# A change to a kernel

A Trainium2 kernel in raw Bass. Each change is traced through the code before it is run; then its result is given, and at the end why.

## The inputs

From the reference program:

~~~python
D_MODEL = 1024
BATCH = 1
SEQ = 128
DEPTH = 4
DEC_BATCH = 1
DEC_SEQ = 128
PAST_LEN = 128
GRID_W = 64
N_MIXERS = 4
N_LAYERS_FOURIER = (DEPTH + 3) // 4
N_LAYERS_NA = (DEPTH + 2) // 4
N_LAYERS_GMLP = (DEPTH + 1) // 4
N_LAYERS_SSD = DEPTH // 4
N_MOD = 6
EPS = 1e-6
NEG_INF = -1e30
FNET_GROUPS = 8
FNET_GROUP_DIM = D_MODEL // FNET_GROUPS
NA_HEADS = 16
NA_HEAD_DIM = D_MODEL // NA_HEADS
NA_WIN_ROWS_MAX = 8
NA_WIN_COLS = 16
NA_COL_BLOCK = 16
NA_COL_BAND = NA_COL_BLOCK + NA_WIN_COLS
CTX_Q_BLOCK = 128
GMLP_CHUNK = 128
GMLP_DFF = 2 * D_MODEL
GMLP_GROUPS = 8
GMLP_GROUP_DIM = GMLP_DFF // GMLP_GROUPS
SSD_D_INNER = 2 * D_MODEL
SSD_HEAD_DIM = 64
SSD_HEADS = SSD_D_INNER // SSD_HEAD_DIM
SSD_GROUPS = 8
SSD_STATE = 128
SSD_CONV = 4
SSD_CHUNK = 128
SSD_CONV_DIM = SSD_D_INNER + 2 * SSD_GROUPS * SSD_STATE
SSD_PROJ = SSD_D_INNER + SSD_CONV_DIM + 2 * SSD_HEADS
MOE_GROUPS = 4
MOE_EXPERTS_PER_GROUP = 4
MOE_EXPERTS = MOE_GROUPS * MOE_EXPERTS_PER_GROUP
~~~

The reference program's inputs, by name, type and shape:

~~~text
x_prompt: float32 [1, 128, 1024]
x_sample: float32 [1, 128, 1024]
cache_k: float32 [1, 1, 16, 128, 64]
cache_v: float32 [1, 1, 16, 128, 64]
state_ssm_fwd: float32 [1, 1, 32, 64, 128]
state_ssm_bwd: float32 [1, 1, 32, 64, 128]
c: float32 [1, 1024]
c_ctx: float32 [1024]
ada_w: float32 [4, 1024, 6144]
ada_b: float32 [4, 6144]
norm1_g: float32 [4, 1024]
norm2_g: float32 [4, 1024]
final_g: float32 [1024]
fnet_w_o: float32 [1, 1024, 1024]
na_w_qkv: float32 [1, 1024, 3072]
na_w_o: float32 [1, 1024, 1024]
na_rpb: float32 [1, 16, 15, 31]
gmlp_w_in: float32 [1, 1024, 4096]
gmlp_g_v: float32 [1, 2048]
gmlp_w_s: float32 [1, 8, 128, 128]
gmlp_b_s: float32 [1, 8, 128]
gmlp_w_out: float32 [1, 2048, 1024]
ssd_w_in: float32 [1, 1024, 6208]
ssd_conv_w: float32 [1, 4, 4096]
ssd_conv_b: float32 [1, 4096]
ssd_a_log: float32 [1, 2, 32]
ssd_dt_bias: float32 [1, 2, 32]
ssd_d_skip: float32 [1, 32]
ssd_g_norm: float32 [1, 2048]
ssd_w_out: float32 [1, 2048, 1024]
moe_w_gr: float32 [4, 1024, 4]
moe_b_gr: float32 [4, 4]
moe_w_er: float32 [4, 1024, 16]
moe_b_er: float32 [4, 16]
moe_w_gate: float32 [4, 16, 1024, 512]
moe_w_up: float32 [4, 16, 1024, 512]
moe_w_down: float32 [4, 16, 512, 1024]
~~~

## The kernel

This version passes the check below. Parts that the changes do not touch are left out, as marked.

~~~python
import numpy as np
import concourse.bass as bass
from concourse import mybir
from contextlib import ExitStack
FP32 = mybir.dt.float32
ALU = mybir.AluOpType
ACT = mybir.ActivationFunctionType
AX = mybir.AxisListType
P = 128
D = 1024
DC = D // P
S = 2
T = S * P
# ... lines 14 to 16 left out
SLOT_COLS = 512
NMOD = 6
HEADS = 16
HD = 64
# ... lines 21 to 25 left out
SG = 8
HPG = 4
SH = 32
# ... lines 29 to 35 stand in the diff
ROUNDS = 3
ROUND_COLS = NMOD * D // ROUNDS
QUARTERS = 4
# ... lines 39 to 72 left out
def build(nc, a, o):
    ctx = ExitStack()
    with ctx:
        def sb(name, shape):
            return ctx.enter_context(nc.sbuf_tensor(name, shape, FP32))
        def sem(name):
            return ctx.enter_context(nc.semaphore(name))
# ... lines 80 to 83 left out
        gate = sb("gate", [P, 2, S, D])
# ... lines 85 to 89 left out
        adarow = sb("adarow", [P, SLOT_COLS])
# ... lines 91 to 96 left out
        stat = sb("stat", [P, 32])
        outtmp = sb("outtmp", [P, 2, SLOT_COLS])
# ... lines 99 to 145 left out
        bs = carve(9216, SG, P)
        gt = carve(10240, 2, T)
        xbcT = carve(0, 32, T)
        zs = carve(8192, S, 2 * D)
        segs = carve(12288, 4, 512)
        ttri = carve(14336, 2, 512)
        yfix = carve(15360, 1, 256)
        xtok = acc[:, 0, :].rearrange("p (u n) -> p u n", u=2)
        cbm = outtmp[:, 1, :].rearrange("p (u n) -> p u n", u=4)
        dtx = acc[:, 1, :].rearrange("p (u n) -> p u n", u=4)
        dtxw = xn[:, 0, :].rearrange("p (u n) -> p u n", u=4)
        stout = gate[:, 1, 0, :].rearrange("p (u n) -> p u n", u=2)
        ttri2 = gate[:, 1, 1, :].rearrange("p (d n) -> p d n", d=2)
        offs = outtmp[:, 0:1, :]
# ... lines 160 to 168 stand in the diff
            v = ps[i][:, :int(np.prod(shape))]
            if len(shape) == 2:
                v = v.rearrange("p (a b) -> p a b", a=shape[0])
            elif len(shape) == 3:
                v = v.rearrange("p (a b c) -> p a b c", a=shape[0], b=shape[1])
            return v
        def vec(name):
            n, w = VEC_AT[name]
            return vecs[:, n:n + w]
        def mat(name):
            return mats[:, MAT_AT[name], :]
        def slot(k):
            return ring[:, k % RING, :].rearrange("p (c n) -> p c n", c=DC)
        spill_w = [gate[:, 0, :, :].rearrange("p s n -> p (s n)"), acc[:, :, :].rearrange("p s n -> p (s n)")]
# ... lines 183 to 195 left out
        turn_mm, mod_ready = sem("turn_mm"), sem("mod_ready")
# ... lines 197 to 214 left out
        dve_chain, pool_chain = sem("dve_chain"), sem("pool_chain")
# ... lines 216 to 222 left out
        sp_mm, sp_ev = sem("spatial_mm"), sem("gated_ready")
        x_mm, x_b, x_cv, x_act = sem("xbc_mm"), sem("xbc_tap"), sem("xbc_conv"), sem("xbc_ready")
        dt_exp, dt_ln = sem("dt_exp"), sem("dt_ln")
# ... lines 226 to 241 stand in the diff
        def block_of(w, rows0, cols):
            return w[rows0:rows0 + D, cols].rearrange("(c p) n -> p c n", p=P)
        ctx.enter_context(nc.allow_non_contiguous_dma("small constants, weight blocks by rows"))
        block = ctx.enter_context(nc.Block())
        @block.sync
        def _(sp):
            def load(k, dst, src):
                if k >= RING:
                    sp.wait_ge(slot_done, k - RING + 1)
                sp.dma_start(dst, src).then_inc(full[k % RING], 16)
            def dense_of(n, w):
                kind, j = w[0], int(w[1:]) if w != "DT" else 0
                if kind == "O":
                    if n == 0:
                        return block_of(a["fnet_w_o"][0], 0, slice(j * SLOT_COLS, (j + 1) * SLOT_COLS))
# ... lines 257 to 260 left out
                src, j = {"Q": (a["na_w_qkv"], j), "I": (a["gmlp_w_in"], j), "X": (a["ssd_w_in"], 4 + j), "Z": (a["ssd_w_in"], j)}[kind]
                return block_of(src[0], 0, slice(j * SLOT_COLS, (j + 1) * SLOT_COLS))
            for k, (n, w) in enumerate(LOADS):
# ... lines 264 to 269 left out
                elif w[0] == "A":
                    la, r, q = (int(x) for x in w[1:].split("."))
                    rows = a["ada_w"][la].rearrange("(c p) n -> p c n", p=P)
                    load(k, slot_rows(k), rows[:, 2 * q:2 * q + 2, r * ROUND_COLS:(r + 1) * ROUND_COLS])
                else:
                    x, h = (int(v) for v in w[1:].split("."))
                    c = 2 if w[0] == "D" else 4
                    rows = a[{"G": "moe_w_gate", "U": "moe_w_up", "D": "moe_w_down"}[w[0]]][l].rearrange("e (p c) n -> p e c n", p=P)
                    load(k, slot_pair(k, c), rows[:, 2 * x:2 * x + 2, c * h:c * h + c, :])
                if w == f"D{SPILL_AT - 1}.1":
                    sp.wait_ge(ov_known, n + 1)
                    flag = sp.value_load(ovi[0:1, 0:1], min_val=0, max_val=1)
                    with sp.If(flag > 0):
                        sp.wait_ge(v_go, 1 * n + 1)
                        with sp.Fori(0, E) as e:
                            for q, wn in enumerate(("moe_w_gate", "moe_w_up", "moe_w_down")):
# ... lines 286 to 289 left out
                                rows = a[wn][l].rearrange("e (c p) n -> e p c n", p=P)[bass.ds(e, 1)]
                                for h in range(2):
                                    c = 4 if q < 2 else 2
                                    dst = spill_w[h].rearrange("p (c n) -> p c n", c=c)
                                    src = rows[:, :, c * h:c * h + c, :].rearrange("o p c n -> p (o c) n")
                                    sp.dma_start(dst, src).then_inc(v_w, 16)
# ... lines 296 to 298 left out
        def _(pool):
# ... lines 300 to 306 left out
            pool.dma_start(rbias[:, :, 0:EG], a["moe_b_gr"].partition_broadcast(P)).then_inc(consts_in, 16)
            pool.dma_start(rbias[:, :, EG:NR], a["moe_b_er"].partition_broadcast(P)).then_inc(consts_in, 16)
            for j in range(EG):
                pool.memset(first[:, j:j + 1], float(EG - j)).then_inc(pool_chain, 1)
            for n, l in enumerate(LAYERS):
# ... lines 312 to 325 left out
                if l == 2:
                    pool.dma_start(wsT, a["wsT"]).then_inc(small_in[2], 16)
                    pool.dma_start(bs, a["gmlp_b_s"][0].partition_broadcast(P)).then_inc(small_in[2], 16)
                if l == 3:
# ... lines 330 to 347 stand in the diff
                            pool.dma_start(h0[:, g % 2, :].rearrange("p (d n) -> p d n", d=2),
                                           a["h0T"][:, :, g * 256:(g + 1) * 256]).then_inc(h0_in[g % 2], 16)
                        if 2 <= u <= SG + 1:
                            pool.wait_ge(off_ev, u - 1)
                            for d, name in enumerate(("new_state_ssm_fwd", "new_state_ssm_bwd")):
# ... lines 353 to 358 stand in the diff
                pool.wait_ge(fin_ready, s + 1)
                pool.dma_start(o["y_prompt" if s == 0 else "y_sample"][0], xn[:, s, :]).then_inc(fin_out, 16)
            pool.wait_ge(fin_out, 16 * S)
            if 1 in LAYERS:
                pool.wait_ge(kv_out, 32)
            if 3 in LAYERS:
                for e in range(2):
                    pool.wait_ge(st_out[e], 32 * SG // 2)
        @block.tensor
        def _(pe):
            def arrive(k):
                pe.wait_ge(full[k % RING], 16 * (k // RING + 1))
            def dense_chan(k, m, dst, src=at, nk=DC):
                for c in range(nk):
                    last = nc.tensor.matmul(dst, slot(k)[:, c, m * P:(m + 1) * P], src[:, c, :],
                                            start=(c == 0), stop=(c == nk - 1))
                return last
            def dense_tok(k, s, dst, src=at, c0=0, nk=DC, start=True, stop=True, cols=SLOT_COLS, wc0=0):
                for c in range(nk):
# ... lines 378 to 383 stand in the diff
                    for kk in range(halves):
# ... lines 385 to 390 stand in the diff
                        last.then_inc(slot_done, 1)
            def ada_slot(n, w):
                l, r, q = (int(x) for x in w[1:].split("."))
# ... lines 394 to 411 left out
            def ada_turned(l, r):
# ... lines 413 to 421 left out
                last.then_inc(turn_mm, 1)
            def gate_rows(n, which):
                pe.wait_ge(ada_ev, 3 * n + which + 2)
                for s in range(S):
                    for h in range(2):
                        g = 2 * which + h
                        rows = slice(64 * which, 64 * which + 64)
                        nc.tensor.matmul(ps[gate_bank(s, h)][:, :], mats[rows, MAT_AT["ident"], 32 * g + s:32 * g + s + 1].to_broadcast([64, P]),
                                         gaterow[rows, :], start=True, stop=True).then_inc(gate_mm, 1)
# ... lines 431 to 449 left out
                last = nc.tensor.transpose(bank(5, 2, P)[0:96, hh, :], vecs[:, at0:at0 + 96], mat("ident"))
# ... lines 451 to 453 left out
            for n, l in enumerate(LAYERS):
# ... lines 455 to 461 left out
                if l == 0:
# ... lines 463 to 471 left out
                    def fourier_cols(u):
# ... lines 473 to 475 left out
                        for gi in range(2):
                            dst = bank(2 + u % 2, 2, P)[:, gi, :]
                            src = f1[:, u % 2, :].rearrange("p (g x c) -> p g x c", g=2, x=2)
# ... lines 479 to 499 left out
                elif l == 1:
# ... lines 501 to 530 left out
                            last = nc.tensor.transpose(bank(4 + h, 4, P)[:, c, :], kT[:, 4 * h + c, 0:P], mat("ident"))
# ... lines 532 to 556 left out
                    def weighted_values(u):
# ... lines 558 to 564 left out
                        for hh in range(2):
                            cols = slice((2 * j + hh) * HD, (2 * j + hh + 1) * HD)
# ... lines 567 to 571 left out
                    U = S * DC
# ... lines 573 to 581 left out
                elif l == 2:
# ... lines 583 to 616 left out
                    pe.wait_ge(sp_ev, SG)
                    pe.wait_ge(mod_ready, 3 * (n + 2))
                    out_proj(n, uT, 2)
                else:
# ... lines 621 to 636 left out
                    for s in range(S):
                        last = dense_tok(k, s, ps[4][:, s * 64:(s + 1) * 64], cols=64)
                    last.then_inc(slot_done, 1)
                    k_z = AT[n, "Z0"]
                    def z_half(j, s, half, dst):
                        last = dense_tok(k_z + j, s, dst, c0=half * DC // 2, wc0=half * DC // 2, nk=DC // 2,
# ... lines 643 to 645 left out
                    arrive(k_z)
                    for s in range(S):
                        pe.wait_ge(x_cv, 13 + s)
# ... lines 649 to 663 stand in the diff
                        if u:
                            pe.wait_ge(xt_ev, u)
                        nc.tensor.transpose(ps[0][:, 0:P], xbcT[:, 2 * g, tok], mat("ident"))
                        nc.tensor.transpose(ps[0][:, P:2 * P], xbcT[:, 2 * g + 1, tok], mat("ident"))
# ... lines 668 to 687 stand in the diff
                        for h in range(HPG):
                            for d in range(2):
                                last = nc.tensor.matmul(ps[3][:, h * HD:(h + 1) * HD], segs[:, t + d, h * P:(h + 1) * P],
                                                        dtx[:, t + d, h * HD:(h + 1) * HD], start=(d == 0), stop=(d == 1))
                        if s == 0:
                            for d in range(2):
                                for hp in range(2):
                                    last = nc.tensor.matmul(bank(4, 4, P)[:, 2 * d + hp, :], dtxw[:, t + d, hp * P:(hp + 1) * P],
                                                            xtok[:, u % 2, 2 * P:3 * P], start=True, stop=True)
                        else:
# ... lines 698 to 714 stand in the diff
                        if 1 <= i <= 12:
                            e = (i - 1) // 2
                            s, j = divmod(e, 3)
                            if i % 2:
                                arrive(k_z + j + 1)
# ... lines 720 to 733 stand in the diff
                    pe.wait_ge(h_ready, 8 * n + 4)
                    gate_rows(n, 1)
                pe.wait_ge(at_act, S * (2 * n + 2))
# ... lines 737 to 748 left out
                            last = nc.tensor.transpose(bank(2 * s + h, 4, P)[:, c, :], at[:, 4 * h + c, s * P:(s + 1) * P], mat("ident"))
                        last.then_inc(tok_mm, 1)
                pe.wait_ge(sel_ready, n + 1)
                nc.tensor.matmul(bank(5, S + 1, E)[:, 0, :], mat("t_lt"), sel16[:, 0, :], start=True, stop=True)
                nc.tensor.matmul(bank(5, S + 1, E)[:, 1, :], mat("t_lt"), sel16[:, 1, :], start=True, stop=False)
                nc.tensor.matmul(bank(5, S + 1, E)[:, 1, :], mat("ones"), sel16[:, 0, :], start=False, stop=True)
                nc.tensor.matmul(bank(5, S + 1, E)[:, 2, :], mat("ones"), sel16[:, 0, :], start=True, stop=False)
                nc.tensor.matmul(bank(5, S + 1, E)[:, 2, :], mat("ones"), sel16[:, 1, :], start=False, stop=True).then_inc(pos_mm, 1)
                def gather(g):
                    G = EG * n + g
# ... lines 759 to 776 left out
                            last = nc.tensor.transpose(bank(3, 2, S, P)[:, pl, s, :], onehot_w[:, s, pl * P:(pl + 1) * P], mat("ident"))
                    last.then_inc(gt_mm, 1)
                def pair_rows(x, w, b):
                    for h in range(2):
                        k = AT[n, f"{w}{x}.{h}"]
                        arrive(k)
                        for c in range(4):
                            for e in range(2):
                                rows = xg[:, x // 2 % 2, 4 * h + c, (x % 2) * P + e * CAP:(x % 2) * P + (e + 1) * CAP]
# ... lines 786 to 799 left out
                        last = nc.tensor.transpose(bank(2, 4, P)[:, c, :], actv[:, 0, c * P:(c + 1) * P], mat("ident"))
# ... lines 801 to 814 left out
                def scatter(g):
                    G = EG * n + g
# ... lines 817 to 852 left out
                                last = nc.tensor.transpose(bank(2, 4, P)[:, c, :], actv[:, 0, c * P:(c + 1) * P], mat("ident"))
# ... lines 854 to 896 left out
        def _(act):
# ... lines 898 to 934 left out
            def norm_scaled(n, which):
                t = 2 * n + which
                act.wait_ge(gsc_ready, 2 * n + which + 1)
                for s in range(S):
                    act.wait_ge(tr_mm, 4 * t + 2 * s + 1)
                    for c in range(4):
                        last = A(at[:, c, s * P:(s + 1) * P], bank(2 * s, 4, P)[:, c, :], ACT.Identity,
                                 scale=gscs[n % 2][:, which, c, s:s + 1], bias=modts[n % 2][:, 3 * which * DC + c, s:s + 1])
                    last.then_inc(at_act, 1)
            for n, l in enumerate(LAYERS):
# ... lines 945 to 954 left out
                elif l == 1:
# ... lines 956 to 971 left out
                    U = S * DC
# ... lines 973 to 989 left out
                elif l == 2:
# ... lines 991 to 1008 left out
                    for s in range(S):
                        A(acc[:, :, :].rearrange("p a b -> p (a b)"), vg[:, s, :], ACT.Square,
                          accum_out=stat[:, 6 + s:7 + s]).then_inc(vsq, 1)
                        act.wait_ge(vsq, s + 1)
                    for s in range(S):
                        act.wait_ge(vvar, s + 1)
                        A(stat[:, 10 + s:11 + s], stat[:, 8 + s:9 + s], ACT.Sqrt).then_inc(vrstd, 1)
                else:
                    cw, cb = vec("conv_w"), vec("conv_b")
                    for u in range(17):
                        if u < 16:
# ... lines 1020 to 1024 left out
                            for m in range(2):
                                c = 2 * u + m
                                last = A(xbcT[:, c, :], bank(u % 4, 2, T)[:, m, :], ACT.Identity,
                                         scale=cw[:, 64 + c:65 + c], bias=cb[:, c:c + 1])
# ... lines 1029 to 1031 left out
                        if u:
                            act.wait_ge(x_cv, u)
                            A(xbcT[:, 2 * u - 2:2 * u, :], xbcT[:, 2 * u - 2:2 * u, :], ACT.Silu).then_inc(x_act, 1)
# ... lines 1035 to 1037 left out
                    A(dtw[:, 2, :], dtw[:, 1, :], ACT.Exp).then_inc(dt_exp, 1)
                    act.wait_ge(dt_abs, 2)
                    A(dtw[:, 4, :], dtw[:, 3, :], ACT.Ln).then_inc(dt_ln, 1)
                    def gate_z(j, s, src):
# ... lines 1042 to 1045 left out
                        A(zs[:, s, j * 512:(j + 1) * 512], src, ACT.Silu).then_inc(z_ev, 1)
                    for s in range(S):
                        gate_z(0, s, ps[s][:, :])
                    gn = vec("gn")
                    def y_square(s):
                        act.wait_ge(y_done, SG * (s + 1))
                        if s:
                            act.wait_ge(ysq, 1)
                        A(at[:, :, :].rearrange("p a b -> p (a b)"), zs[:, s, :], ACT.Square,
                          accum_out=stat[:, 12 + s:13 + s]).then_inc(ysq, 1)
# ... lines 1056 to 1068 stand in the diff
                            act.wait_ge(xt_mm, i + 1)
                            if i >= 2:
                                act.wait_ge(yg_mm, i - 1)
                                act.wait_ge(y_done, i - 1)
                            A(xtok[:, i % 2, :], ps[0][:, :], ACT.Copy).then_inc(xt_ev, 1)
                            for d in range(2):
                                act.wait_ge(seg_ready, 2 * i + d + 1)
                                A(segs[:, 2 * (i % 2) + d, :], segs[:, 2 * (i % 2) + d, :], ACT.Exp).then_inc(dec_ready, 1)
                        if 1 <= i <= SG:
                            act.wait_ge(yg_mm, i)
                            if i > 2:
                                act.wait_ge(st_out[(i - 1) % 2], 32 * ((i - 1) // 2))
                            A(stout[:, (i - 1) % 2, :], ps[4][:, :], ACT.Copy).then_inc(off_ev, 1)
                        if i in range(2, 13, 2):
                            e = i // 2 - 1
                            gate_z(e % 3 + 1, e // 3, ps[6 + e % 2][:, :])
                        if i == 13:
# ... lines 1086 to 1100 stand in the diff
                if n == 0:
                    ada_evicted(0, 2)
                    gates(0, 1)
# ... lines 1104 to 1109 left out
                for s in range(S):
                    for h in range(2):
                        act.wait_ge(tok_mm, 4 * n + 2 * s + h + 1)
                        A(xn[:, s, :].rearrange("p (c q) -> p q c", c=DC)[:, h * 64:(h + 1) * 64, :],
                          ps[2 * s + h].rearrange("p (q c) -> p q c", c=DC), ACT.Copy).then_inc(tok_ev, 1)
                def gathered(g):
                    G = EG * n + g
                    for t in range(4):
                        act.wait_ge(xg_mm, 4 * G + t + 1)
                        A(xg[:, g % 2, 2 * t:2 * t + 2, :], bank(4 + t % 2, 2, XG * CAP), ACT.Copy).then_inc(xg_ev, 1)
# ... lines 1120 to 1122 left out
                    A(ghT[:, g % 2, :, :], bank(3, 2, T), ACT.Copy).then_inc(gt_ev, 1)
                def y_evicted(x):
# ... lines 1125 to 1127 left out
                    A(ysb[:, x % 4, :].rearrange("p (j n) -> p j n", j=2), psum[:, 6:8, :], ACT.Copy).then_inc(y_ev, 1)
                def spilled():
                    with act.Fori(0, E) as e:
                        for s in range(S):
# ... lines 1132 to 1135 left out
                            A(vactT[:, :, :], bank(2, 4, P), ACT.Copy).then_inc(v_t_ev, 1)
# ... lines 1137 to 1161 left out
        def _(dve):
            V = nc.vector
            count = [0]
            def link(ins):
                count[0] += 1
                ins.then_inc(dve_chain, 1)
                dve.wait_ge(dve_chain, count[0])
# ... lines 1169 to 1172 left out
            def root_input(col_in, col_out, width, signal):
                link(V.tensor_scalar(stat[:, col_out:col_out + 1], stat[:, col_in:col_in + 1], 1.0 / width, EPS, ALU.mult, ALU.add))
                V.reciprocal(stat[:, col_out:col_out + 1], stat[:, col_out:col_out + 1]).then_inc(signal, 1)
# ... lines 1176 to 1178 left out
            def norm_scale(t, s):
# ... lines 1180 to 1184 left out
                else:
                    V.tensor_scalar(xn[:, s, :], hid[:, s, :], stat[:, 4 + s:5 + s], None, ALU.mult).then_inc(xn_ready, 1)
# ... lines 1187 to 1196 left out
            def modulation(l, r):
                modt = modts[l % 2]
                dve.wait_ge(turn_mm, 3 * l + r + 1)
                if r == 0 and l >= 2:
                    dve.wait_ge(at_act, S * 2 * (l - 1))
                cols = (slice(0, 16), slice(24, 32), slice(32, 40))[r]
                V.tensor_copy(modt[:, cols, :], bank(6, NMOD * DC, S)[:, cols, :]).then_inc(mod_ready, 1)
                if r != 1:
                    w = r // 2
                    dve.wait_ge(mod_ready, 3 * l + r + 1)
                    g = vec("g1" if w == 0 else "g2")[:, l * DC:(l + 1) * DC]
                    V.scalar_tensor_tensor(gscs[l % 2][:, w, :, :], modt[:, (3 * w + 1) * DC:(3 * w + 2) * DC, :], 1.0,
                                           g.unsqueeze(2).to_broadcast([P, DC, S]), ALU.add, ALU.mult).then_inc(gsc_ready, 1)
            def add_mixer(n, k_last):
                t = 2 * n + 1
                for j in range(2):
                    for s in range(S):
                        if s:
                            dve.wait_ge(slot_done, k_last[j] + 1)
                        else:
                            dve.wait_ge(o_mm, 2 * n + j + 1)
# ... lines 1218 to 1224 stand in the diff
                            dve.wait_ge(h_ready, 8 * n + 3 + s)
                            norm_scale(t, s)
            def first_of_max(vals, m, tmp, onehot, signal=None):
                link(V.tensor_tensor(tmp, vals, m.to_broadcast([P, S, EG]), ALU.is_equal))
                link(V.tensor_tensor(tmp, tmp, first[:, :].unsqueeze(1).to_broadcast([P, S, EG]), ALU.mult))
                link(V.tensor_reduce(m, tmp, AX.X, ALU.max))
                last = V.tensor_tensor(onehot, tmp, m.to_broadcast([P, S, EG]), ALU.is_equal)
# ... lines 1232 to 1235 left out
            def route(n, l):
# ... lines 1237 to 1243 left out
                V.tensor_tensor(R(1), gl, one(0).to_broadcast([P, S, EG]), ALU.subtract).then_inc(rexp_in, 1)
# ... lines 1245 to 1249 left out
                V.tensor_tensor(R(6), R(5), one(2).to_broadcast([P, S, EG]), ALU.subtract).then_inc(rexp_in, 1)
# ... lines 1251 to 1257 left out
                V.tensor_tensor(by_group(sel16[:, :, :]), R(4).unsqueeze(3).to_broadcast([P, S, EG, EG]),
                                R(12).unsqueeze(2).to_broadcast([P, S, EG, EG]), ALU.mult).then_inc(sel_ready, 1)
# ... lines 1260 to 1276 left out
            def build_onehot(n, g):
                G = EG * n + g
# ... lines 1279 to 1282 left out
                heads = lambda v: v.rearrange("p s (e j) -> p s e j", e=XG)
# ... lines 1284 to 1287 left out
            for n, l in enumerate(LAYERS):
# ... lines 1289 to 1302 left out
                elif l == 1:
# ... lines 1304 to 1317 left out
                    U = S * DC
# ... lines 1319 to 1340 left out
                elif l == 2:
# ... lines 1342 to 1346 left out
                    for s in range(S):
                        dve.wait_ge(vrstd, s + 1)
                        V.tensor_scalar(vg[:, s, :], vg[:, s, :], stat[:, 10 + s:11 + s], None, ALU.mult).then_inc(vn_ready, 1)
# ... lines 1350 to 1362 left out
                else:
                    cw = vec("conv_w")
                    for u in range(16):
                        dve.wait_ge(x_b, u + 1)
                        for tap, (o0, i0, w) in ((0, (2, 0, P - 2)), (1, (1, 0, P - 1)), (3, (0, 1, P - 1))):
                            for m in range(2):
                                c = 2 * u + m
                                x = xbcT[:, c, :].rearrange("p (s t) -> p s t", s=S)
                                src = bank(u % 4, 2, T)[:, m, :].rearrange("p (s t) -> p s t", s=S)
# ... lines 1372 to 1379 left out
                    W2 = lambda q: dtw[:, q, :].rearrange("p (s h) -> p s h", s=S)
                    both = lambda r: dtb[:, r, :].unsqueeze(1).to_broadcast([P, S, 64])
                    link(V.tensor_tensor(W2(0), bank(4, S, 64), both(0), ALU.add))
# ... lines 1383 to 1390 left out
                    dve.wait_ge(dt_ln, 1)
                    link(V.tensor_tensor(W(4), W(4), W(6), ALU.add))
                    link(V.tensor_tensor(W(4), W(4), W(5), ALU.mult))
# ... lines 1394 to 1403 stand in the diff
                        s, g = divmod(u, SG)
                        return s, g, 2 * (u % 2), [slice(d * SH + g * HPG, d * SH + (g + 1) * HPG) for d in range(2)]
                    def group_operands(u):
# ... lines 1407 to 1433 stand in the diff
                        s, g, t, hs = of_group(u)
                        if u:
                            dve.wait_ge(y_done, u)
                        link(V.tensor_tensor(heads(yfix[:, 0, :]), heads(xtok[:, u % 2, 0:256]), over(dtb[:, 2, g * HPG:(g + 1) * HPG]), ALU.mult))
                        dve.wait_ge(yg_mm, u + 1)
                        link(V.tensor_tensor(yfix[:, 0, :], yfix[:, 0, :], ps[3][:, 0:256], ALU.add))
                        if s == 1:
                            for d in range(2):
                                cols = slice(d * 256, (d + 1) * 256)
                                last = V.tensor_tensor(heads(offs[:, 0, cols]), heads(ps[4][:, cols]), over(edec[:, 1, hs[d]]), ALU.mult)
# ... lines 1444 to 1447 left out
                        dve.wait_ge(z_ev, (1 + s) if j == 0 else 2 + 3 * s + j)
                        zg = zs[:, s, g * 256:(g + 1) * 256]
                        V.tensor_tensor(zg, zg, yfix[:, 0, :], ALU.mult).then_inc(y_done, 1)
# ... lines 1451 to 1460 stand in the diff
                        if i:
# ... lines 1462 to 1478 stand in the diff
                build_onehot(n, 0)
                spill_known(n)
# ... lines 1481 to 1491 left out
                def add_rows(g, i):
                    G = EG * n + g
                    s, j = divmod(i, 2)
                    cols = slice(j * 512, (j + 1) * 512)
                    b = 4 + (i if g == EG - 1 else i % 2)
                    dve.wait_ge(out_mm, 4 * G + i + 1)
                    V.tensor_tensor(outtmp[:, j, :], ps[b][:, :], gate[:, 1, s, cols], ALU.mult).then_inc(out_scaled, 1)
# ... lines 1499 to 1503 left out
                def spilled():
                    V.memset(stat[:, 28:29], 0.0).then_inc(v_go, 1)
# ... lines 1506 to 1602 left out
~~~

## The check

Each version is built for the chip and then run in the instruction-level simulator with its race detector on. The run must end, and the outputs must be finite and agree with the reference within bounds. A version can fail by a data race, a semaphore race, a deadlock, NaN or inf, wrong values, a read of memory that it has not written, or a refusal by the build. The simulator fills memory that was never written with NaN and refuses most reads of bytes that still belong to an earlier tile.

## Change 1, to the kernel above

~~~diff
--- before.py
+++ after.py
@@ -29,7 +29,6 @@
 XBC = 4096
 ARENA = 15616
 LAYERS = (0, 1, 2, 3)
-Y_BANKS = ((5, 6, 7, 5), (0, 1, 2, 3))
 XG = E // EG
 CAP = 64
 PAIRS = E // 2
@@ -160,9 +159,10 @@
         h0 = xn[:, 1, :].rearrange("p (u n) -> p u n", u=2)
         dtw = sb("dtw", [P, 8, S * 64])
         adt = sb("adt", [P, S, 64])
-        nadt = sb("nadt", [P, S, 64])
+        acs = sb("acs", [P, S, 64])
         edec = sb("edec", [P, 2, 64])
         dtb = sb("dtb", [P, 3, 64])
+        acs_rows = nc.dram_tensor("acs_rows", (P, P), FP32, kind="Internal").ap()
         psum = ctx.enter_context(nc.psum_tensor("psum", [P, 8, 512], FP32))
         ps = [psum[:, i, :] for i in range(8)]
         def bank(i, *shape):
@@ -226,16 +226,15 @@
         dt_abs, a_exp = sem("dt_abs"), sem("a_exp")
         adt_ready, cum_mm, edec_ready = sem("adt_ready"), sem("cum_mm"), sem("edec_ready")
         z_mm, z_ev = sem("z_mm"), sem("z_ev")
-        xt_mm, xt_ev, tt_ready = sem("xtok_mm"), sem("xtok_ev"), sem("tri_dt_ready")
-        seg_mm, seg_ready, dec_ready, m_ready = sem("seg_mm"), sem("seg_ready"), sem("decay_ready"), sem("mix_ready")
+        xt_mm, xt_ev = sem("xtok_mm"), sem("xtok_ev")
+        acs_ready, acs_saved, acs_in = sem("acs_ready"), sem("acs_saved"), [sem("acs_in_even"), sem("acs_in_odd")]
+        seg_ready, dec_ready, m_ready = sem("seg_ready"), sem("decay_ready"), sem("mix_ready")
         dtx_step, cbm_step = sem("dtx_step"), sem("cbm_step")
         dtx_ready, yg_mm, y_done = sem("dtx_ready"), sem("yg_mm"), sem("y_done")
         off_ev = sem("off_ev")
         st_out = [sem("states_out_even"), sem("states_out_odd")]
         h0_in = [sem("h0_in_even"), sem("h0_in_odd")]
-        yt_dve = sem("yT_dve_ready")
-        ysq, yvar, yrstd, yn_ready, yt_mm, yt_ev = (sem("y_sq"), sem("y_var"), sem("y_rstd"), sem("yn_ready"),
-                                                     sem("yT_mm"), sem("yT_ready"))
+        ysq, yvar, yrstd, yt_mm, yt_ev = sem("y_sq"), sem("y_var"), sem("y_rstd"), sem("yT_mm"), sem("yT_ready")
         kv_out, fin_ready, fin_out = sem("kv_out"), sem("fin_ready"), sem("fin_out")
         def gate_bank(s, h):
             return 4 + 2 * s + h
@@ -330,18 +329,22 @@
                     pool.dma_start(dtb[:, 0, :], a["ssd_dt_bias"][0].rearrange("a b -> (a b)").partition_broadcast(P)).then_inc(small_in[3], 16)
                     pool.dma_start(dtb[:, 1, :], a["ssd_a_log"][0].rearrange("a b -> (a b)").partition_broadcast(P)).then_inc(small_in[3], 16)
                     pool.dma_start(dtb[:, 2, 0:SH], a["ssd_d_skip"][0].partition_broadcast(P)).then_inc(small_in[3], 16)
-                    pool.wait_ge(adt_ready, 1)
                     tri = [mat("t_le"), mat("t_ge")]
+                    heads = lambda x: x.rearrange("p (h e) -> p h e", h=HPG)
+                    over = lambda x: x.unsqueeze(2).to_broadcast([P, HPG, HD])
+                    W2 = lambda q: dtw[:, q, :].rearrange("p (s h) -> p s h", s=S)
+                    def spread_rows(u):
+                        s, g = divmod(u, SG)
+                        pool.dma_start((ttri2 if u % 2 else ttri)[:, :, :],
+                                       acs_rows.rearrange("(s d g h) l -> s g d (h l)", s=S, d=2, g=SG)[s, g].partition_broadcast(P))\
+                            .then_inc(acs_in[u % 2], 16)
+                    pool.wait_ge(acs_ready, 1)
+                    pool.dma_start(acs_rows, adarow[:, 0:P]).then_inc(acs_saved, 16)
+                    pool.wait_ge(acs_saved, 16)
+                    spread_rows(0)
+                    spread_rows(1)
                     for u in range(S * SG):
                         s, g = divmod(u, SG)
-                        if u >= 2:
-                            pool.wait_ge(seg_mm, 2 * (u - 1))
-                        for d in range(2):
-                            pool.tensor_tensor(
-                                (ttri2 if u % 2 else ttri)[:, d, :].rearrange("p (h l) -> p h l", h=HPG),
-                                tri[d].unsqueeze(1).to_broadcast([P, HPG, P]),
-                                adt[:, s, d * SH + g * HPG:d * SH + (g + 1) * HPG].unsqueeze(2).to_broadcast([P, HPG, P]),
-                                ALU.mult).then_inc(tt_ready, 1)
                         if s == 1:
                             if g >= 2:
                                 pool.wait_ge(yg_mm, u - 1)
@@ -353,6 +356,26 @@
                                 pool.dma_start(
                                     o[name][0, 0, (u - 2) * HPG:(u - 1) * HPG].rearrange("(a b) p n -> (b p) a n", a=2),
                                     stout[:, u % 2, d * 256:(d + 1) * 256].rearrange("p (a n) -> p a n", a=2)).then_inc(st_out[u % 2], 16)
+                        t = 2 * (u % 2)
+                        hs = [slice(d * SH + g * HPG, d * SH + (g + 1) * HPG) for d in range(2)]
+                        pool.wait_ge(xt_ev, u + 1)
+                        if u >= 2:
+                            pool.wait_ge(yg_mm, u - 1)
+                            pool.wait_ge(m_ready, 2 * (u - 1))
+                        for d in range(2):
+                            last = pool.tensor_tensor(heads(dtx[:, t + d, :]), heads(xtok[:, u % 2, 0:256]), over(W2(7)[:, s, hs[d]]), ALU.mult)
+                        last.then_inc(dtx_step, 1)
+                        for d in range(2):
+                            last = pool.tensor_tensor(cbm[:, t + d, :], xtok[:, u % 2, 384:512], tri[d], ALU.mult)
+                        last.then_inc(cbm_step, 1)
+                        if s == 0:
+                            pool.wait_ge(dtx_step, u + 1)
+                            for d in range(2):
+                                last = pool.tensor_tensor(heads(dtxw[:, t + d, :]), heads(dtx[:, t + d, :]), over(edec[:, 0, hs[d]]), ALU.mult)
+                            last.then_inc(dtx_ready, 1)
+                        if u + 2 < S * SG:
+                            pool.wait_ge(seg_ready, 2 * (u + 1))
+                            spread_rows(u + 2)
             pool.wait_ge(h_ready, 8 * (DEPTH - 1) + 4)
             pool.dma_start(finalg[:, 0, :], a["final_g"].partition_broadcast(P)).then_inc(finalg_in, 16)
             for s in range(S):
@@ -378,6 +401,15 @@
                     last = nc.tensor.matmul(dst, src[:, c0 + c, s * P:(s + 1) * P], slot(k)[:, wc0 + c, 0:cols],
                                             start=(start and c == 0), stop=(stop and c == nk - 1))
                 return last
+            def y_turned(u):
+                s, g = divmod(u, SG)
+                pe.wait_ge(y_done, u + 1)
+                if u >= 2:
+                    pe.wait_ge(yt_ev, u - 1)
+                for c in range(2):
+                    last = nc.tensor.transpose(ps[1 + u % 2][:, c * P:(c + 1) * P],
+                                               zs[:, s, (2 * g + c) * P:(2 * g + c + 1) * P], mat("ident"))
+                last.then_inc(yt_mm, 1)
             def out_proj(n, src, halves):
                 pe.wait_ge(gate_ev, 8 * n + 4)
                 for j in range(2):
@@ -385,6 +417,10 @@
                         k = AT[n, f"O{j * halves + kk}"]
                         arrive(k)
                         for s in range(S):
+                            if n == 3 and j + kk == 0 and s:
+                                pe.wait_ge(y_done, S * SG)
+                                y_turned(S * SG - 1)
+                                pe.wait_ge(yt_ev, S * SG)
                             last = dense_tok(k, s, ps[4 + 2 * j + s][:, :], src, kk * DC, DC, kk == 0, kk == halves - 1)
                             if kk == halves - 1 and s == 0:
                                 last.then_inc(o_mm, 1)
@@ -649,15 +685,20 @@
                         for half in range(2):
                             z_half(0, s, half, ps[s][:, :])
                     pe.wait_ge(adt_ready, 1)
-                    cums = [(0, 0, "t_gt"), (0, 1, "t_lt"), (1, 0, "t_le"), (1, 1, "t_ge")]
-                    for s, d, m in cums:
-                        last = nc.tensor.matmul(ps[5][:, s * 64 + d * SH:s * 64 + (d + 1) * SH], mat(m),
-                                                adt[:, s, d * SH:(d + 1) * SH], start=True, stop=True)
+                    tri = [mat("t_le"), mat("t_ge")]
+                    for s in range(S):
+                        for d in range(2):
+                            nc.tensor.matmul(ps[4][32 * (2 * s + d):32 * (2 * s + d + 1), 0:P], adt[:, s, d * SH:(d + 1) * SH], tri[d],
+                                             start=True, stop=True)
+                    cums = [(0, 0, "t_gt"), (0, 1, "t_lt"), (1, 0, "t_le"), (1, 1, "t_ge"), (2, 0, "t_le"), (2, 1, "t_ge"),
+                            (3, 0, "t_le"), (3, 1, "t_ge")]
+                    for i, d, m in cums:
+                        last = nc.tensor.matmul(ps[5][:, i * 64 + d * SH:i * 64 + (d + 1) * SH], mat(m),
+                                                adt[:, i % 2, d * SH:(d + 1) * SH], start=True, stop=True)
                     last.then_inc(cum_mm, 1)
                     pe.wait_ge(x_act, 16)
                     pe.wait_ge(z_ev, 2)
                     pe.wait_ge(edec_ready, 1)
-                    tri = [mat("t_le"), mat("t_ge")]
                     def group_inputs(u):
                         s, g = divmod(u, SG)
                         tok = slice(s * P, (s + 1) * P)
@@ -668,20 +709,15 @@
                         nc.tensor.transpose(ps[0][:, 2 * P:3 * P], xbcT[:, 16 + g, tok], mat("ident"))
                         nc.tensor.matmul(ps[0][:, 3 * P:4 * P], xbcT[:, 16 + g, tok], xbcT[:, 24 + g, tok],
                                          start=True, stop=True).then_inc(xt_mm, 1)
-                        for d in range(2):
-                            pe.wait_ge(tt_ready, 2 * u + d + 1)
-                            if u:
-                                pe.wait_ge(seg_ready, 2 * (u - 1) + d + 1)
-                            nc.tensor.matmul(ps[1 + d][:, :], mat("ones"), (ttri2 if u % 2 else ttri)[:, d, :], start=True, stop=False)
-                            nc.tensor.matmul(bank(1 + d, HPG, P), tri[d],
-                                             nadt[:, s, d * SH + g * HPG:d * SH + (g + 1) * HPG].unsqueeze(2).to_broadcast([P, HPG, P]),
-                                             start=False, stop=True).then_inc(seg_mm, 1)
                     def group_outputs(u):
                         s, g = divmod(u, SG)
                         t = 2 * (u % 2)
                         tok = slice(s * P, (s + 1) * P)
                         pe.wait_ge(m_ready, 2 * u + 2)
-                        pe.wait_ge(dtx_ready, u + 1)
+                        if s == 0:
+                            pe.wait_ge(dtx_ready, u + 1)
+                        else:
+                            pe.wait_ge(dtx_step, u + 1)
                         if u:
                             pe.wait_ge(y_done, u)
                             pe.wait_ge(off_ev, min(u, SG))
@@ -698,17 +734,6 @@
                             pe.wait_ge(h0_in[g % 2], 16 * (g // 2 + 1))
                             last = nc.tensor.matmul(ps[4][:, :], xbcT[:, 24 + g, tok], h0[:, g % 2, :], start=True, stop=True)
                         last.then_inc(yg_mm, 1)
-                    def y_transposes(s):
-                        pe.wait_ge(yn_ready, s + 1)
-                        for q in range(4):
-                            if s == 0 and q == 0:
-                                pe.wait_ge(z_ev, 8)
-                            if s == 0 and q == 3:
-                                pe.wait_ge(yt_ev, 1)
-                            for c in range(4):
-                                last = nc.tensor.transpose(bank(Y_BANKS[s][q], 4, P)[:, c, :],
-                                                           zs[:, s, (4 * q + c) * P:(4 * q + c + 1) * P], mat("ident"))
-                            last.then_inc(yt_mm, 1)
                     for i in range(S * SG + 1):
                         if i < S * SG:
                             group_inputs(i)
@@ -720,14 +745,13 @@
                                 if e >= 2:
                                     pe.wait_ge(z_ev, e + 1)
                             z_half(j + 1, s, (i - 1) % 2, ps[6 + e % 2][:, :])
-                        if i == S * SG:
-                            y_transposes(0)
+                        if i >= 2:
+                            y_turned(i - 2)
                         if i:
                             group_outputs(i - 1)
-                    pe.wait_ge(y_done, S * SG)
-                    y_transposes(1)
-                    pe.wait_ge(yt_ev, 6)
-                    pe.wait_ge(yt_dve, 2)
+                    pe.wait_ge(yt_ev, SG)
+                    pe.wait_ge(z_ev, 8)
+                    pe.wait_ge(off_ev, SG)
                     out_proj(n, xbcT, 2)
                 norm_transposes(n, 1)
                 if l == 3:
@@ -1056,13 +1080,17 @@
                     def y_root(s):
                         act.wait_ge(yvar, s + 1)
                         A(stat[:, 16 + s:17 + s], stat[:, 14 + s:15 + s], ACT.Sqrt).then_inc(yrstd, 1)
-                    def y_scaled(s, q):
-                        act.wait_ge(yt_mm, 4 * s + q + 1)
-                        for c in range(4):
-                            last = A(xbcT[:, 4 * q + c, s * P:(s + 1) * P], bank(Y_BANKS[s][q], 4, P)[:, c, :], ACT.Identity,
-                                     scale=gn[:, 4 * q + c:4 * q + c + 1])
+                    def y_scaled(u):
+                        s, g = divmod(u, SG)
+                        act.wait_ge(yt_mm, u + 1)
+                        for c in range(2):
+                            last = A(xbcT[:, 2 * g + c, s * P:(s + 1) * P], ps[1 + u % 2][:, c * P:(c + 1) * P], ACT.Identity,
+                                     scale=gn[:, 2 * g + c:2 * g + c + 1])
                         last.then_inc(yt_ev, 1)
                     act.wait_ge(cum_mm, 1)
+                    act.wait_ge(turn_mm, 12)
+                    A(adarow[:, 0:P], ps[4][:, 0:P], ACT.Copy).then_inc(acs_ready, 1)
+                    A(acs[:, :, :], ps[5][:, 128:256].rearrange("p (s h) -> p s h", s=S), ACT.Copy)
                     A(edec[:, :, :], bank(5, 2, 64), ACT.Exp).then_inc(edec_ready, 1)
                     for i in range(S * SG + 1):
                         if i < S * SG:
@@ -1086,15 +1114,13 @@
                             y_square(0)
                         if i == 14:
                             y_root(0)
-                        if i == S * SG:
-                            for q in range(4):
-                                y_scaled(0, q)
+                        if i >= 2:
+                            y_scaled(i - 2)
+                    y_scaled(S * SG - 1)
                     y_square(1)
                     y_root(1)
-                    for q in (0, 2):
-                        y_scaled(1, q)
                 if l == 3:
-                    act.wait_ge(seg_mm, 2 * S * SG)
+                    act.wait_ge(seg_ready, 2 * S * SG)
                     for e in range(2):
                         act.wait_ge(st_out[e], 32 * SG // 2)
                 norm_stats(n, 1)
@@ -1218,7 +1244,12 @@
                         if j == 0 and s == 0:
                             dve.wait_ge(gate_ev, 8 * n + 4)
                         cols = slice(j * 512, (j + 1) * 512)
-                        link(V.tensor_tensor(outtmp[:, s, :], ps[4 + 2 * j + s][:, :], gate[:, 0, s, cols], ALU.mult))
+                        if n == 3:
+                            dve.wait_ge(yrstd, s + 1)
+                            link(V.scalar_tensor_tensor(outtmp[:, s, :], ps[4 + 2 * j + s][:, :], stat[:, 16 + s:17 + s], gate[:, 0, s, cols],
+                                                        ALU.mult, ALU.mult))
+                        else:
+                            link(V.tensor_tensor(outtmp[:, s, :], ps[4 + 2 * j + s][:, :], gate[:, 0, s, cols], ALU.mult))
                         V.tensor_tensor(hid[:, s, cols], hid[:, s, cols], outtmp[:, s, :], ALU.add).then_inc(h_ready, 1)
                         if j == 1:
                             norm_root(t, s)
@@ -1394,10 +1425,8 @@
                     link(V.tensor_tensor(W(4), W(4), W(2), ALU.mult))
                     link(V.scalar_tensor_tensor(W(7), W(0), 0.0, W(4), ALU.max, ALU.add))
                     dve.wait_ge(a_exp, 1)
-                    link(V.tensor_tensor(nadt[:, :, :], W2(7), both(1), ALU.mult))
-                    V.tensor_scalar(adt[:, :, :], nadt[:, :, :], -1.0, None, ALU.mult).then_inc(adt_ready, 1)
+                    V.scalar_tensor_tensor(adt[:, :, :], W2(7), -1.0, both(1), ALU.mult, ALU.mult).then_inc(adt_ready, 1)
                     dve.wait_ge(edec_ready, 1)
-                    tri = [mat("t_le"), mat("t_ge")]
                     heads = lambda x: x.rearrange("p (h e) -> p h e", h=HPG)
                     over = lambda x: x.unsqueeze(2).to_broadcast([P, HPG, HD])
                     def of_group(u):
@@ -1407,27 +1436,16 @@
                         s, g, t, hs = of_group(u)
                         if u >= 2:
                             dve.wait_ge(yg_mm, u - 1)
+                        dve.wait_ge(acs_in[u % 2], 16 * (u // 2 + 1))
+                        rows = (ttri2 if u % 2 else ttri).rearrange("p d (h l) -> p d h l", h=HPG)
                         for d in range(2):
-                            dve.wait_ge(seg_mm, 2 * u + d + 1)
-                            V.tensor_scalar(segs[:, t + d, :], ps[1 + d][:, :], 0.0, None, ALU.min).then_inc(seg_ready, 1)
-                        dve.wait_ge(xt_ev, u + 1)
-                        x = heads(xtok[:, u % 2, 0:256])
-                        for d in range(2):
-                            last = V.tensor_tensor(heads(dtx[:, t + d, :]), x, over(W2(7)[:, s, hs[d]]), ALU.mult)
-                            if d:
-                                last.then_inc(dtx_step, 1)
-                        for d in range(2):
-                            V.tensor_tensor(cbm[:, t + d, :], xtok[:, u % 2, 384:512], tri[d], ALU.mult).then_inc(cbm_step, 1)
-                        dve.wait_ge(dtx_step, u + 1)
-                        if s == 0:
-                            for d in range(2):
-                                last = V.tensor_tensor(heads(dtxw[:, t + d, :]), heads(dtx[:, t + d, :]), over(edec[:, 0, hs[d]]), ALU.mult)
-                            last.then_inc(dtx_ready, 1)
-                        else:
-                            V.memset(stat[:, 27:28], 0.0).then_inc(dtx_ready, 1)
+                            for h in range(HPG):
+                                own = acs[:, s, d * SH + g * HPG + h:d * SH + g * HPG + h + 1]
+                                last = V.tensor_scalar(segs[:, t + d, h * P:(h + 1) * P], rows[:, d, h, :], own, own, ALU.min, ALU.subtract)
+                            last.then_inc(seg_ready, 1)
+                        dve.wait_ge(cbm_step, u + 1)
                         for d in range(2):
                             dve.wait_ge(dec_ready, 2 * u + d + 1)
-                            dve.wait_ge(cbm_step, 2 * u + d + 1)
                             V.tensor_tensor(heads(segs[:, t + d, :]), heads(segs[:, t + d, :]),
                                             cbm[:, t + d, :].unsqueeze(1).to_broadcast([P, HPG, P]), ALU.mult).then_inc(m_ready, 1)
                     def group_gated(u):
@@ -1451,10 +1469,6 @@
                     def y_root_input(s):
                         dve.wait_ge(ysq, s + 1)
                         root_input(12 + s, 14 + s, 2 * D, yvar)
-                    def y_normalised(s):
-                        dve.wait_ge(y_done, SG * (s + 1))
-                        dve.wait_ge(yrstd, s + 1)
-                        V.tensor_scalar(zs[:, s, :], zs[:, s, :], stat[:, 16 + s:17 + s], None, ALU.mult).then_inc(yn_ready, 1)
                     for i in range(S * SG + 1):
                         if i < S * SG:
                             group_operands(i)
@@ -1462,17 +1476,7 @@
                             group_gated(i - 1)
                         if i == 14:
                             y_root_input(0)
-                        if i == 15:
-                            y_normalised(0)
                     y_root_input(1)
-                    y_normalised(1)
-                    gn = vec("gn")
-                    for q in (1, 3):
-                        dve.wait_ge(yt_mm, 4 + q + 1)
-                        for c in range(4):
-                            last = V.tensor_scalar(xbcT[:, 4 * q + c, P:2 * P], bank(Y_BANKS[1][q], 4, P)[:, c, :],
-                                                   gn[:, 4 * q + c:4 * q + c + 1], None, ALU.mult)
-                        last.then_inc(yt_dve, 1)
                     add_mixer(n, [AT[n, "O1"], AT[n, "O3"]])
                 modulate(n, 1)
                 route(n, l)
~~~

### Trace

1. Hunks in the diff's order.
- `Y_BANKS` goes; `nadt` goes; `acs` [P,2,64] and DRAM `acs_rows` [128,128] are added.
- Semaphores: `tt_ready`, `seg_mm`, `yt_dve`, `yn_ready` go; `acs_ready`, `acs_saved`, `acs_in[2]` come.
- Pool: the ttri products are replaced by broadcast DMAs `spread_rows`; Pool also takes over `dtx`, `cbm`, `dtxw`.
- PE: `y_turned(u)` uses banks 1 and 2; `out_proj` gains waits for n == 3 at s = 1; cumulative sums go to banks 4 and 5; the seg matmuls go; the waits before `out_proj` change.
- ACT: copies into `adarow` and `acs`; `y_scaled(u)` per group.
- DVE: `add_mixer` multiplies by rstd; `segs` comes from `rows` and `own`; normalisation and the DVE share of the scaling go.

2. New cumulative sums. `ps[4][32 * (2 * s + d):...]` takes four M=32 outputs at partitions 0, 32, 64, 96. The Trainium skill's PSUM page makes the zero region bank × quadrant, so four `start=True` matmuls do not disturb each other. All 128 rows are written before the copy `A(adarow[:, 0:P], ps[4][:, 0:P]...)`. In bank 5, i=0,1 fill columns 0:128 (edec) and i=2,3 fill 128:256 (acs); `adt[:, i % 2]` gives samples 0,1,0,1. `cum_mm` rides the last matmul, and matmuls finish in order. The earlier reader of bank 4, `W2(0)`, is a linked DVE op ahead of `adt_ready`. Closed.

3. `adarow` reuse. Can `act.wait_ge(turn_mm, 12)` hang? PE in layer 2 waits `mod_ready, 3 * (n + 2)` = 12, and `modulation` counts once after each turn, so all 12 turns precede layer 3. It closes.

4. DRAM trip. Row index is 64s + 32d + 4g + h, which matches `(s d g h)`. The pair h, l is contiguous, so `[s, g]` is [2,512], as is the destination. The save waits `acs_ready`, the reads wait `acs_saved` 16. Trips: u=0 and u=1 use separate semaphores; `spread_rows(2)` follows `seg_ready` 2, after DVE consumed `acs_in[0]` 16; `spread_rows(15)` follows `seg_ready` 28. DVE waits 16·(u//2+1): 16, 16, 32, ..., 128. No two transfers share one count in flight. Closed.

5. Segment values. Old: A[l] − A[p], capped at 0. New: min(A[l], A[p]) − A[p], the same. `own` is a [P,1] fp32 pointer scalar, used twice with one dtype, legal. `acs` is written by ACT ahead of `edec`, whose `edec_ready` DVE waits on; the ACT queue is FIFO. adt's sign is kept: W7·(−1)·both(1). Closed.

6. Pool operands. For u: `xt_ev` u+1 orders xtok and edec; for u ≥ 2, `yg_mm` u−1 frees dtx and dtxw, and `m_ready` 2(u−1) frees cbm. dtxw reads dtx after `dtx_step` u+1, so the Pool rule about waits is kept. `cbm_step` u+1 and `m_ready` 2u+2 stand between Pool's reads of xtok and its overwrite by ACT at i+2, since ACT waits `yg_mm` i−1. For s = 1 PE waits `dtx_step` instead, and `dtx_ready` stops at 8. No Pool operand is in PSUM. Closed.

7. Does Pool's wait `off_ev` u−1, ahead of its products for u, close a cycle? At u=5 it needs `off_ev` 4, ACT's trip 4, hence `yg_mm` 4 = outputs of group 3 and the exps of group 4. Those need Pool's work for group 3 and the rows for 4, spread at Pool's trip 2. PE at i=4 also needs `y_done` 3 and `xt_ev` 4, both from earlier trips. No cycle. At ACT's i=14, `y_root(0)` needs DVE's `group_gated(13)`, thus `yg_mm` 14; PE at i=14 needs `yt_ev` 11, given at ACT's i=12. Closed.

8. `y_turned` on banks 1 and 2. u=0 comes at i=2, after `z_ev` 2 freed bank 1; u=5 waits `yt_ev` 4, so u=3 has left bank 2. `y_scaled(u)` overwrites xbcT chunks 2g, 2g+1 after `yt_mm` u+1, which PE issues later than `group_inputs(u)`. Scaling by rstd moves behind the projection, which is per token and so equivalent; DVE waits `yrstd` s+1. Closed.

9. The end of the PE loop. At i=16 PE does `y_turned(14)`, waiting `y_done` 15, then `group_outputs(15)`, waiting `y_done` 15 and `off_ev` 8. With s=1 that last group writes `ps[4][:, :]` (`matmul(ps[4][:, :], xbcT[:, 24 + g, tok], h0...)`) and increments `yg_mm` to 16.
On DVE, `group_gated(15)` waits `yg_mm` 16, adds `ps[3]`, and then reads `heads(ps[4][:, cols])` twice, for d = 0, 1, before `y_done` 16.

10. Which wait holds PE's next write of bank 4? The removed lines held `pe.wait_ge(y_done, S * SG)`. Now come `yt_ev` 8, `z_ev` 8, `off_ev` 8, then `out_proj(n, xbcT, 2)`. There j=0, kk=0, s=0 goes straight to `dense_tok(k, s, ps[4 + 2 * j + s][:, :], ...)`, which is `ps[4]` with start=True. The new `pe.wait_ge(y_done, S * SG)` has the condition `and s`, so it comes only at s=1, after the s=0 matmuls into bank 4.

11. Could another wait order it? `yt_ev` 8 is reached when ACT scales group 7 at i=9; `off_ev` 8 is ACT's i=8; `z_ev` 8 is ACT's i=12. None follows DVE's work on group 15. `arrive(k)` waits a weight load, freed by `slot_done`, which PE's own matmuls raise. `gate_ev` 8n+4 is ACT's work: ACT's loop and its tail up to `norm_stats`, as printed, raise no `gate_ev`, and PE issues no `gate_rows` between the groups and this wait. The count must therefore already be due before the loop; otherwise PE would stop there. The definitions in left-out lines cannot tie it to `group_gated(15)`. `off_ev` protects bank 4 only from ACT's reads for s=0; the DVE reads for s=1 have no guard.

12. Effect. After `yg_mm` 16, PE's first out-projection matmuls write bank 4 on all quadrants, while DVE first does a linked add on `ps[3]`, then reads bank 4. The PSUM page calls a TensorE write against a VectorE read in one bank × quadrant a collision, and the bytes are the same ones. The old data can also be replaced before DVE reads it, but the missing order is there on every schedule.

13. Remaining places. Bank 5 at s=1 was last read by ACT for edec and acs, before `edec_ready`; banks 6 and 7 are covered by `z_ev` 8. `y_turned(15)` goes to bank 2 after `yt_ev` 14. ACT's `y_scaled(15)` waits `yt_mm` 16, which PE reaches with no need of the later `y_square(1)`, so no deadlock. `seg_ready` 32 protects ttri2 before gate row 1 is rewritten.

14. Weighing: one fault was found, and it is certain: the unordered access to bank 4 between `group_gated(15)` and the first `out_proj` matmul of layer 3. The race detector should report it before any output is compared. Wrong values would be only a secondary result. The forecast is a data race in PSUM.

Verdict before the run: it fails with a data race (chance of passing: 4 in 100).

### Result

The version failed with a data race.

~~~text
PsumBankConflict: PSUM bank conflict (core 0): DVE READ(psum) and the earlier PE WRITE(psum) both use PSUM bank 4, partitions 0-31, and nothing orders them: the earlier instruction is PE instruction #3791 and engine DVE is only synchronized with PE instructions through #3783.
Prior Instruction I-6079 :  PE Matmult out=[dt.float32@psum_set+2048:[[4096, 128], [1, 512]]] in=[dt.float32@ring_set+15872:[[16384, 128], [1, 512]], dt.float32@arena_set+1792:[[15616, 128], [1, 128]]] start_tensor_calc=False stop_tensor_calc=False tile_size=(128, 128) tile_position=(0, 0) 
Current Instruction I-10363 : DVE TensorTensor wait:S[dve_chain]>=307 out=[dt.float32@outtmp_set:[[1024, 128], [1, 256]]] in=[dt.float32@psum_set+2048:[[4096, 128], [1, 256]], dt.float32@edec_set+92:[[128, 128], [1, 4], [0, 64]]] op=AluOpType.mult 
~~~

## Trying a fix

Steps 9 to 11 found this. PE #3791 is the `O0` matmul for s = 0 on chunk 7 (`arena_set+1792`); the DVE read, at `edec_set+92` = 64 + 28, is group 15, d = 0. PE must wait for `y_done` 16 before `out_proj`.

~~~diff
--- before.py
+++ after.py
@@ -753,4 +753,5 @@
                     pe.wait_ge(z_ev, 8)
                     pe.wait_ge(off_ev, SG)
+                    pe.wait_ge(y_done, S * SG)
                     out_proj(n, xbcT, 2)
                 norm_transposes(n, 1)
~~~

`group_gated(15)` raises `y_done` to 16 after both reads of bank 4, so no out-projection write can precede them. The wait closes no cycle: DVE needs `yg_mm` 16, already issued, and `z_ev` 8, while `y_turned(15)` comes later on PE and only ACT's tail waits for it. The later equal wait stays harmless. Banks 5 to 7 have earlier guards. The risk is a second fault that the first one hid. Chance of passing: 90 in 100.

The patched version passed the check.

The run confirms that `y_done` 16 ahead of the s=0 matmuls orders bank 4, and that nothing else fails the check; the patched version was not run on a chip. "PE must wait for `y_done` 16 before `out_proj`" is too strict: `arrive(k)` inside it writes no bank, so the wait could follow it. The patch gives up the overlap of the s=0 projection with group 15's DVE work. The equal wait at s=1 is now redundant. Lines 1444 to 1447 of `group_gated` are left out, so that its waits there close no cycle, and that its `z_ev` count for group 15 is 8, is inferred from the printed lines; the run that ended agrees with it.

## Why change 1 failed

The deciding rule, from the PSUM page and the message: two engines on one bank × quadrant need an order. Before the change, `pe.wait_ge(y_done, S * SG)` ahead of `y_transposes(1)` gave it for every later write of bank 4.

A run on a chip could go wrong as well: where the two accesses overlap in time the page gives `PSUM_COLLISION` with wrong data, and without an overlap the bytes could be overwritten before they are read.

The trace in hindsight. The forecast of a data race was right, and steps 9 to 11 decided it; they hold but for the last clause of step 11. "the DVE reads for s=1 have no guard" is too wide: `group_outputs(15)` waits `y_done` 15, which puts the reads of groups 8 to 14 ahead of every later write of bank 4 by PE. Only the reads of group 15 have no guard. Recounted: `seg_ready` 28 before `spread_rows(15)`, `yt_ev` 11 at ACT's i=12, `yt_ev` 14 before `y_turned(15)` and `mod_ready` 12 all hold. Step 11 rested partly on left-out lines: that no `gate_ev` ties PE to DVE was inferred, and the message settles it, since no wait held PE's write behind DVE's read. The closings in steps 2 to 8 and in step 13, the projection's banks 5, 6 and 7 included, agree with the patched version, which keeps those lines; that is simulator evidence only.

To carry over. When a wait is moved later so that work can start earlier, list what the work now ahead of it reads and writes, and name the last conflicting access on every other engine; in PSUM any access by another engine to the same bank × quadrant conflicts. A count that is reached before the last group's access does not by itself order that access.
